# A change to a kernel

A Trainium2 kernel in raw Bass. Each change is traced through the code before it is run; then its result is given, and at the end why.

## The inputs

From the reference program:

~~~python
D_MODEL = 2048
BATCH = 1
SEQ = 256
DEPTH = 2
N_A_LAYERS = DEPTH // 2
N_B_LAYERS = DEPTH - N_A_LAYERS
RWKV_HEAD = 64
RWKV_HEADS = D_MODEL // RWKV_HEAD
D_DECAY_LORA = max(32, int(round(1.8 * D_MODEL ** 0.5 / 32)) * 32)
D_AAA_LORA = max(32, int(round(1.8 * D_MODEL ** 0.5 / 32)) * 32)
D_GATE_LORA = max(32, int(round(0.6 * D_MODEL ** 0.8 / 32)) * 32)
GN_EPS = 64e-5
MOBA_HEAD_DIM = 128
MOBA_HEADS = D_MODEL // MOBA_HEAD_DIM
MOBA_BLOCK = 256
MOBA_TOPK = 3
MOBA_Q_CHUNK = 32
NEG = -1e30
D_FF = ((8 * D_MODEL // 3 + 255) // 256) * 256
ALPHA = (2 * DEPTH) ** 0.25
BETA = (8 * DEPTH) ** -0.25
LN_EPS = 1e-5
kernel_name = "yoco_rwkv7_moba_deepnorm"
_drawn_inputs = setup_inputs
def setup_inputs(seed: int = 0) -> dict:
    key = jax.random.key(seed)
    ks = iter(jax.random.split(key, 40))
    f32 = jnp.float32
    D, F, H, N = D_MODEL, D_FF, RWKV_HEADS, RWKV_HEAD
    A, Bn = N_A_LAYERS, N_B_LAYERS
    HD = MOBA_HEADS * MOBA_HEAD_DIM
    def dense(shape, fan_in, scale=1.0):
        return jax.random.normal(next(ks), shape, f32) * (scale * fan_in ** -0.5)
    def noise(shape, s):
        return jax.random.normal(next(ks), shape, f32) * s
    ratio = jnp.arange(D, dtype=f32) / (D - 1)
    w0_base = -6.0 + 5.0 * ratio ** 0.85 + 0.5
    return {
        "x": jax.random.normal(next(ks), (BATCH, SEQ, D), f32),
        "a_mix": jax.random.uniform(next(ks), (A, 6, D), f32, 0.1, 0.9),
        "a_w_r": dense((A, D, D), D),
        "a_w_k": dense((A, D, D), D),
        "a_w_v": dense((A, D, D), D),
        "a_w_o": dense((A, D, D), D, BETA),
        "a_w0": w0_base[None, :] + noise((A, D), 0.1),
        "a_w1": dense((A, D, D_DECAY_LORA), D, 0.1),
        "a_w2": dense((A, D_DECAY_LORA, D), D_DECAY_LORA, 0.1),
        "a_a0": noise((A, D), 0.1),
        "a_a1": dense((A, D, D_AAA_LORA), D, 0.1),
        "a_a2": dense((A, D_AAA_LORA, D), D_AAA_LORA, 0.1),
        "a_g1": dense((A, D, D_GATE_LORA), D),
        "a_g2": dense((A, D_GATE_LORA, D), D_GATE_LORA),
        "a_k_k": 0.85 + noise((A, D), 0.02),
        "a_k_a": 1.0 + noise((A, D), 0.02),
        "a_r_k": -0.04 + noise((A, H, N), 0.02),
        "a_lnx_w": 1.0 + noise((A, D), 0.02),
        "a_lnx_b": noise((A, D), 0.02),
        "kv_w_k": dense((D, HD), D),
        "kv_w_v": dense((D, HD), D),
        "b_w_q": dense((Bn, D, HD), D),
        "b_w_o": dense((Bn, HD, D), HD, BETA),
        "ffn_w_gate": dense((DEPTH, D, F), D),
        "ffn_w_up": dense((DEPTH, D, F), D),
        "ffn_w_down": dense((DEPTH, F, D), F, BETA),
        "ln1_w": 1.0 + noise((DEPTH, D), 0.02),
        "ln1_b": noise((DEPTH, D), 0.02),
        "ln2_w": 1.0 + noise((DEPTH, D), 0.02),
        "ln2_b": noise((DEPTH, D), 0.02),
    }
def setup_inputs(seed=0):
    import zlib
    import numpy as np
    out = dict(_drawn_inputs(seed))
    spreads = {}
    factors = {'a_w1': 8.0,
     'a_w2': 8.0,
     'a_a0': 5.771,
     'a_a1': 8.0,
     'a_a2': 8.0,
     'a_k_k': 8.0,
     'a_k_a': 8.0,
     'a_r_k': 7.811,
     'a_lnx_w': 8.0,
     'a_lnx_b': 8.0}
    for name, (base, spread) in spreads.items():
        noise = np.random.default_rng([zlib.crc32(name.encode()), seed]).standard_normal(out[name].shape)
        drawn = base * np.exp(spread * noise) if base else spread * noise
        out[name] = __import__('jax').numpy.asarray(drawn.astype(out[name].dtype))
    for name, factor in factors.items():
        out[name] = (out[name] * factor).astype(out[name].dtype)
    return out
~~~

## The kernel

This version passes the check below. Parts that the changes do not touch are left out, as marked.

~~~python
from contextlib import ExitStack
import numpy as np
import concourse.bass as bass
from concourse import mybir
F32 = mybir.dt.float32
F32R = mybir.dt.float32r
ALU = mybir.AluOpType
ACT = mybir.ActivationFunctionType
AX = mybir.AxisListType
P = 128
D = 2048
T = 256
TT = T // P
KT = D // P
NB = 512
# ... lines 16 to 20 left out
RING = 4
# ... lines 22 to 26 left out
CJ = KT // KC
# ... lines 28 to 32 left out
PAIRS = D // P
GROUPS = PAIRS // 2
# ... lines 35 to 52 left out
STEPS = 8
# ... lines 54 to 95 left out
PH = {}
_c = _j = 0
for _name, _jobs, _per in (("proj", 10, CJ), ("wo", NJ, CJ), ("up0", 2 * FB, CJ), ("down0", NJ, CF), ("kvq", 12, CJ),
                           ("ao", NJ, CJ), ("up1", 2 * FB, CJ), ("down1", NJ, CF)):
    assert _c % RING == 0 and _j % 2 == 0
    PH[_name] = (_c, _j)
# ... lines 102 to 104 left out
LANDED = {PH[n][0] + RING + e: e for n in ("up0", "kvq", "up1") for e in range(PLAIN)}
class Count:
    def __init__(self, sem):
        self.sem, self.base, self.n = sem, 0, 0
    def up(self, ins):
        ins.then_inc(self.sem, 1)
# ... lines 111 to 120 left out
def trunk(nc, x, rows, rwkv_rows, lora, w, consts, ln_rows, y):
    with ExitStack() as ctx:
        def sem(name):
            return ctx.enter_context(nc.semaphore(name))
        def sb(name, shape, dt=F32, stack=ctx):
            return stack.enter_context(nc.sbuf_tensor(name, shape, dt))
# ... lines 127 to 134 left out
        bsum = sb("bsum", [P, TT, 2 * PAIRS])
# ... lines 136 to 146 left out
        ident = sb("ident", [P, P])
# ... lines 148 to 150 left out
        with ExitStack() as early:
            big = sb("big", [P, 124 * 256], stack=early)
        with ExitStack() as early:
            held = sb("held", [P, 36 * 256], F32R, stack=early)
        common = sb("common", [P, 36 * 256])
        hThi = sb("hThi", [P, FT, T], F32R)
        hTlo = sb("hTlo", [P, FT, T], F32R)
        ps = ctx.enter_context(nc.psum_tensor("ps", [P, 8, NB], F32))
        def carve(base, at, *shape):
            n = int(np.prod(shape))
            v = base[:, at:at + n]
            if len(shape) == 1:
                return v
            names = "abcd"[:len(shape)]
            return v.rearrange(f"p ({' '.join(names)}) -> p {' '.join(names)}", **{q: n for q, n in zip(names[:-1], shape[:-1])})
        KB = 256
        K_ = carve(big, 0, TT, D)
        L_ = carve(big, 16 * KB, TT, D)
        hw = carve(big, 32 * KB, T)
        ha = carve(big, 33 * KB, T)
        hg = carve(big, 34 * KB, 2, T)
        mtmp = carve(big, 36 * KB, 2, KC, T)
        R_ = carve(big, 40 * KB, TT, D)
        KN_ = carve(big, 56 * KB, TT, D)
        A_ = carve(big, 72 * KB, TT, D)
        xT = carve(big, 88 * KB, KT, T + 1)
        V_ = carve(big, 88 * KB, TT, D)
        xxT = carve(big, 104 * KB + KB // 2, KT, T)
        LK = big[:, 16 * KB:96 * KB].rearrange("p (n x) -> p n x", n=2)
        rowsn = carve(big, 121 * KB, P)
        rowsl = carve(big, 122 * KB, P)
        xn = K_
        w1 = carve(big, 56 * KB, KT, LR)
        a1 = carve(big, 62 * KB, KT, LR)
        g1 = carve(big, 40 * KB, KT, LG)
        mix_w, mix_g = carve(big, 16 * KB, RING2, T), carve(big, 24 * KB, RING2, T)
        mix_a = carve(big, 72 * KB, KT, T)
        warm = carve(big, 36 * KB, T)
        w2 = carve(big, 0, D)
        a2 = carve(big, 8 * KB, D)
# ... lines 191 to 197 left out
        masks = carve(big, 121 * KB, C_CAP - C_TI)
        def mask(at, *shape):
            return carve(masks, at - C_TI, *shape)
        tri_i, ind, eye64 = mask(C_TI, P), mask(C_IND, 2), mask(C_I64, CHUNK)
        mask_lv, mask_ar = mask(C_LM, LEVELS, CHUNK), mask(C_AR, 2 * CHUNK)
        G = [tmp(place, 8 * 4 * CHUNK).rearrange("p (l x t n h c) -> p l x t n h c", l=2, x=2, t=TT, n=2, h=2) for place in ("rec2", "a2t")]
        RI = [tmp(place, 2, 4, 3, CHUNK) for place in ("rec2", "a2t")]
        XT = [tmp(place, 2, 4 * CHUNK) for place in ("rec2", "a2t")]
        X, Z, XS = tmp("rec2", 2, 4 * CHUNK), tmp("rec2", 2, 4 * CHUNK), tmp("rec2", 4 * CHUNK)
        BK = tmp("rec2", 2, 2, TT, P)
        UHW = tmp("a2t", 2, 4, 2, CHUNK)
        MQ = tmp("a2t", 2, 3, P)
        S = tmp("a2t", 2, 3, CHUNK)
        PC = carve(pad_ring, 0, 3, 2, 4)
        y_sq = carve(big, 32 * KB, TT, 2 * P)
        parb, parw = carve(a2t, 28 * KB, 2, 2 * P), carve(a2t, 30 * KB, 2, 2 * P)
        g2p = [tmp("rec2", 2, 2 * P) for _ in range(3)]
        E = carve(big, 36 * KB, 2, TT, 2 * P)
        BH = (A_, K_)
        rk = carve(big, 32 * KB, NB)
        ntmp = carve(big, 36 * KB, TT, NB)
        zf = carve(big, 104 * KB + KB // 2, WHOLE * KC, T)
        rawf = raw[:].rearrange("p s k n -> p s (k n)").rearrange("p s (k n) -> p s k n", k=FK)
        H = carve(common, 0, TT, D)
        Zn = carve(common, 16 * KB, TT, D)
        hF = carve(a2t, KT * T, KT, T)
        gtmp = carve(common, 32 * KB, TT, NB)
        hB = carve(common, 16 * KB, 16, TT, 32)
        hR = carve(common, 20 * KB, 4, 4, TT, 32)
        wb = carve(big, 40 * KB, 2, D)
        wb_last = carve(a2t, 0, 2, D)
        land = carve(big, 88 * KB, PLAIN, KC, NB)
        spare = alo.rearrange("p (s k m) t -> p s k (m t)", s=RING, k=KC)
        done = carve(held, 0, TT, D)
        done_k = [done[:, t, 0:KC * NB].rearrange("p (k n) -> p k n", k=KC) for t in range(TT)]
        held_hi = [spare[:, 0], spare[:, 2], done_k[0], carve(held, 32 * KB, KC, NB)]
        held_lo = [spare[:, 1], spare[:, 3], done_k[1], done[:, :, KC * NB:KC * NB + NB]]
# ... lines 235 to 240 stand in the diff
        PT = [carve(big, (114 + 3 * n) * KB, 2, 3 * P) for n in range(2)]
        cap = carve(big, 120 * KB, 3 * P)
        raw_landed = [sem(f"raw_landed{s}") for s in range(RING)]
        hi_done, split_done, chunk_used = sem("hi_done"), sem("split_done"), sem("chunk_used")
        bank_free = [sem("bank_free0"), sem("bank_free1")]
        x_in = [sem(f"x_in{b}") for b in range(NX)]
        warm_set = sem("warm_set")
        rows_in, lnrows_in, wa2_in, id_in = (sem(n) for n in ("rows_in", "lnrows_in", "wa2_in", "id_in"))
        lora1_in = [sem(f"lora1_in{q}") for q in range(NP)]
        lora1_step = sem("lora1_step")
        xt_made, xt_copied, xx_done, rows_made = (
            sem(n) for n in ("xt_made", "xt_copied", "xx_done", "rows_made"))
        lmix_done, lora1_made, lora1_copied, ones_set, lora2_made, lora2_copied = (
            sem(n) for n in ("lmix_done", "lora1_made", "lora1_copied", "ones_set", "lora2_made", "lora2_copied"))
        mix_done, mixhi_done, act_ready = sem("mix_done"), sem("mixhi_done"), sem("act_ready")
        dve_step = sem("dve_step")
        masks_in, h0_in, wb_in, cap_in = (sem(n) for n in ("masks_in", "h0_in", "wb_in", "cap_in"))
        cum_made, cum_read, decay_done, nat_done = (sem(n) for n in ("cum_made", "cum_read", "decay_done", "nat_done"))
        pc_made, pc_set = sem("pc_made"), sem("pc_set")
        ix_set, iz_made, iz_set, ixt_made, ixt_set, first_set, moved = (
            sem(n) for n in ("ix_set", "iz_made", "iz_set", "ixt_made", "ixt_set", "first_set", "moved"))
        y_centred, y_squared = sem("y_centred"), sem("y_squared")
        names = ("tr_made arT_set bkT_set g_made g_set av_made av_set uhw_made uhw_set "
                 "post_made s_made s_set y_made y_set")
        lq = [{n: sem(f"lane{s}_{n}") for n in names.split()} for s in range(2)]
        zz_done, idle_set, y_normed, pool_step = (sem(n) for n in ("zz_done", "idle_set", "y_normed", "pool_step"))
        parb_in, parw_in = ([sem(f"{n}{s}") for s in range(2)] for n in ("parb_in", "parw_in"))
        g2_in = [sem(f"g2_in{s}") for s in range(3)]
        bonus_set, last_z = sem("bonus_set"), sem("last_z")
        npar_in, rk_in, sq_asked, sq_done = (sem(n) for n in ("npar_in", "rk_in", "sq_asked", "sq_done"))
        fill_landed = [sem(f"fill_landed{s}") for s in range(RING)]
        fill_used, fill_copied = sem("fill_used"), sem("fill_copied")
        ix_turned, xt_kept = sem("ix_turned"), sem("xt_kept")
        nk_done = sem("nk_done")
        gate_made, gate_kept = sem("gate_made"), sem("gate_kept")
        z_tr, z_tr_done = sem("z_tr"), sem("z_tr_done")
        zt_kept, zhi_done, w_used = sem("zt_kept"), sem("zhi_done"), sem("w_used")
        tile_done = sem("tile_done")
        var_set, root_set, half_set = (sem(n) for n in ("var_set", "root_set", "half_set"))
        xhat_done, ln_tr, ln_aff, ln_hi, h_done = (sem(n) for n in ("xhat_done", "ln_tr", "ln_aff", "ln_hi", "h_done"))
        h_blocked, h_landed, hhi_done, hlo_done = (sem(n) for n in ("h_blocked", "h_landed", "hhi_done", "hlo_done"))
# ... lines 282 to 287 stand in the diff
            def chunk(c, s, src):
                if not isinstance(c, int) or c >= RING:
                    sp.wait_ge(split_done, c - (RING - 1))
                sp.dma_start(raw[:, s], src.rearrange("(k p) n -> p k n", p=P)).then_inc(raw_landed[s], 16)
            def stream(c0, mats, kt, col):
                for n, m in enumerate(mats):
                    for j in range(kt // KC):
                        c = n * (kt // KC) + j
                        chunk(c0 + c, c % RING, m[j * KC * P:(j + 1) * KC * P, col])
            def stream_first(c0, m, done):
                for ch in range(CJ):
                    rows = m[ch * KC * P:(ch + 1) * KC * P, 0:NB]
                    if c0 + ch in LANDED:
                        s = ch % RING
                        sp.wait_ge(raw_landed[s], (c0 // RING + 1) * 16)
                        sp.wait_ge(chunk_used, done)
                        sp.dma_start(land[:, ch - RING], rows.rearrange("(k p) n -> p k n", p=P)).then_inc(raw_landed[s], 16)
                    else:
                        chunk(c0 + ch, ch % RING, rows)
            def stream_next(c0, m, cs):
                for ch in range(CJ):
                    rows = m[ch * KC * P:(ch + 1) * KC * P, cs]
                    if ch < PLAIN:
                        sp.wait_ge(chunk_used, c0 - CJ + ch + 1)
                        sp.wait_ge(raw_landed[ch], ((c0 + ch) // RING) * 16)
                        sp.dma_start(raw[:, ch], rows.rearrange("(k p) n -> p k n", p=P)).then_inc(raw_landed[ch], 16)
                    else:
                        chunk(c0 + ch, ch % RING, rows)
            def blocks(c0, mats, kt, n, n0=0):
                per = len(mats) * kt // KC
                if per % RING:
                    with sp.Fori(0, n // 2) as i:
                        for b in range(2):
                            for j in range(kt // KC):
                                c = b * (kt // KC) + j
# ... lines 323 to 326 left out
                else:
                    with sp.Fori(0, n) as i:
                        stream(i * per + c0, mats, kt, bass.ds(i * NB + n0 * NB, NB))
# ... lines 330 to 371 left out
            stream_first(PH["kvq"][0], w["kv_k"], PH["kvq"][0] - RING)
            stream_next(PH["kvq"][0] + CJ, w["kv_k"], slice(NB, 2 * NB))
            blocks(PH["kvq"][0] + 2 * CJ, [w["kv_k"]], KT, NJ - 2, 2)
            for n, m in enumerate(("kv_v", "q")):
                blocks(PH["kvq"][0] + (n + 1) * NJ * CJ, [w[m]], KT, NJ)
# ... lines 377 to 391 left out
        def _(pool):
# ... lines 393 to 473 left out
                    load_b(g)
            for g in range(2, 4):
                finish(g)
                load_w(g + 2)
            bonus(GROUPS - 2)
            for g in range(4, GROUPS - 2):
                finish(g)
                load_w(g + 2)
            bonus(GROUPS - 1)
            finish(GROUPS - 2)
            pool.wait_ge(lq[0]["post_made"], GROUPS)
            wait_aside(6, lq[1]["post_made"], GROUPS)
            pool.wait_ge(chunk_used, PH["wo"][0] + RING)
            nc.gpsimd.dma_start(H, xv).then_inc(h0_in, 16)
            lnw = lambda n: ln_rows[n // 2, n % 2].partition_broadcast(P)
            def load_wb(n, ready, value):
                pool.wait_ge(ready, value)
                nc.gpsimd.dma_start(wb, lnw(n)).then_inc(wb_in, 16)
            def root(n, t):
                pool.wait_ge(var_set, n * TT + t + 1)
                nc.gpsimd.tensor_tensor(rstd[:, t:t + 1], var[:, t:t + 1], small[:, 0:1], ALU.pow).then_inc(root_set, 1)
            load_wb(0, z_tr, KT // KC)
            nc.gpsimd.memset(small[:, 0:1], -0.5).then_inc(half_set, 1)
            pool.wait_ge(half_set, 1)
            def turn_hidden(i):
                pool.wait_ge(h_blocked, i + 1)
                for a in range(4):
                    for q in range(4):
                        nc.gpsimd.dma_start(hR[32 * q:32 * (q + 1), a], hB[32 * a:32 * (a + 1), 4 * q:4 * (q + 1)]).then_inc(h_landed, 16)
            for t in range(TT):
                root(0, t)
            for i in range(FB):
                turn_hidden(i)
            root(1, 0)
# ... lines 508 to 514 stand in the diff
                turn_hidden(i)
            pool.wait_ge(chunk_used, PH["down1"][0])
            nc.gpsimd.dma_start(wb_last, lnw(3)).then_inc(wb_in, 16)
            for t in range(TT):
                root(3, t)
        def half(n):
            return slice(n * CHUNK, (n + 1) * CHUNK)
        @block.tensor
        def _(pe):
            mm, tr = nc.tensor.matmul, nc.tensor.transpose
            def chunk(c, ch, parity, kt, hi, lo):
                s = (ch + (CF * parity if kt == FT else 0)) % RING
                pe.wait_ge(split_done, c + (ch + 1))
                for k2 in range(KC):
                    k = ch * KC + k2
                    for t in range(TT):
                        o, tok = ps[:, 2 * parity + t, :], slice(t * P, (t + 1) * P)
                        mm(o, hi[:, k, tok], whi[:, s, k2, :], start=(k == 0), stop=False)
                        mm(o, hi[:, k, tok], wlo[:, s, k2, :], start=False, stop=False)
                        last = mm(o, lo[:, k, tok], whi[:, s, k2, :], start=False, stop=(k == kt - 1))
                last.then_inc(chunk_used, 1)
            def job(c, u, parity, kt, hi, lo):
                pe.wait_ge(bank_free[parity], u + 1)
                for ch in range(kt // KC):
                    chunk(c, ch, parity, kt, hi, lo)
            def last_job(c, u, kt, hi, lo):
                per = kt // KC
                kept = 2 * RING if c + per == CHUNKS else RING
                pe.wait_ge(bank_free[1], u + 1)
                for ch in range(per - kept):
                    chunk(c, ch, 1, kt, hi, lo)
                for t in range(TT):
                    tok = slice(t * P, (t + 1) * P)
                    for ch in range(per - kept, per):
                        s = (ch + (CF if kt == FT else 0)) % RING
# ... lines 550 to 552 left out
                        for k2 in range(KC):
                            k = ch * KC + k2
                            mm(ps[:, 2 + t, :], hi[:, k, tok], wh[:, k2, :], start=False, stop=False)
                            mm(ps[:, 2 + t, :], hi[:, k, tok], wl[:, k2, :], start=False, stop=False)
                            last = mm(ps[:, 2 + t, :], lo[:, k, tok], wh[:, k2, :], start=False, stop=(k == kt - 1))
# ... lines 558 to 561 left out
            def last_two(c, j, kt, hi, lo):
                job(c, j // 2, 0, kt, hi, lo)
                last_job(c + kt // KC, j // 2, kt, hi, lo)
            def first_job(c, u, ready, ready0):
                pe.wait_ge(bank_free[0], u + 1)
# ... lines 567 to 569 left out
            def jobs(c0, j0, n, kt, hi, lo):
                per = kt // KC
                with pe.Fori(0, n // 2) as i:
                    for b in range(2):
                        job(i * (2 * per) + (c0 + b * per), i + j0 // 2, b, kt, hi, lo)
            def x_turned(g):
# ... lines 576 to 578 left out
                for k2 in range(KC):
                    for t in range(TT):
                        k = g * KC + k2
                        last = tr(ps[:, g % 3, k2 * T + t * P:k2 * T + (t + 1) * P], xn[:, t, k * P:(k + 1) * P], ident[:])
                last.then_inc(xt_made, 1)
            def lora_step(k):
# ... lines 585 to 588 left out
                w = mm(ps[0:LR, 4, 0:T], w1[:, k, :], mix_w[:, k % RING2, :], start=(k == 0), stop=last)
                pe.wait_ge(lmix_done, 3 * k + 2)
                a = mm(ps[0:LR, 5, 0:T], a1[:, k, :], mix_a[:, k, :], start=(k == 0), stop=last)
# ... lines 592 to 595 left out
                for m in range(2):
                    g = mm(ps[:, 6 + m, 0:T], g1[:, k, m * P:(m + 1) * P], mix_g[:, k % RING2, :], start=(k == 0), stop=last)
                g.then_inc(lora1_made if last else lora1_step, 1)
            def warm_up(n):
                for _ in range(n):
                    mm(ps[:, 7, 0:T], warm[:, 0:P], warm, start=True, stop=True)
# ... lines 602 to 606 left out
            tr(ps[:, 3, 0:6 * KT], rowsn[0:6 * KT], ident[0:6 * KT, 0:6 * KT]).then_inc(rows_made, 1)
# ... lines 608 to 610 left out
            for k in range(KT):
# ... lines 612 to 614 left out
                if k == 1:
                    pe.wait_ge(lnrows_in, 16)
                    pe.wait_ge(bank_free[0], 1)
                    tr(ps[:, 3, 0:P], rowsl, ident[:]).then_inc(rows_made, 1)
            pe.wait_ge(xt_copied, KT // KC)
            for b in range(2):
                pe.wait_ge(bank_free[b], 1)
            pe.wait_ge(wa2_in, 64)
            pe.wait_ge(ones_set, 2)
            for n in range(2 * NJ):
# ... lines 625 to 629 left out
                for t in range(TT):
                    last = mm(ps[:, LORA_BANKS[n % 3] + t, :], h[0:LR + 1, t * P:(t + 1) * P],
# ... lines 632 to 638 left out
            def decays(g):
# ... lines 640 to 642 left out
                mm(ps[:, 4], tri_i, L_[:, :, cs], start=True, stop=True).then_inc(cum_made, 1)
            def transposes_of(g):
# ... lines 645 to 647 left out
                for a in range(2):
                    for t in range(TT):
                        j = 2 * a + t
                        last = tr(ps[:, 2, j * P:(j + 1) * P], E[:, 0, t, a * P:(a + 1) * P], ident[:])
                last.then_inc(pc_made, 1)
                for a, q in enumerate(lq):
# ... lines 654 to 658 left out
                    for t in range(TT):
                        tr(arT[:, 0, t], KN_[:, t, pairs], ident[:])
                        tr(arT[:, 1, t], R_[:, t, pairs], ident[:])
                    for n in range(2):
                        for t in range(TT):
                            last = tr(bkT[:, n, t], BH[n][:, t, pairs], ident[:])
                    last.then_inc(q["tr_made"], 1)
            def products(g, a):
# ... lines 667 to 669 left out
                for x in range(2):
                    for t in range(TT):
                        for u in range(2):
                            for h in range(2):
                                last = mm(ps[half(u), 4 + 2 * a + h, (x * TT + t) * P:(x * TT + t + 1) * P], BK[half(h), a, x, t, half(u)],
# ... lines 675 to 683 left out
            def values(g):
# ... lines 685 to 688 left out
                crossed(lambda j, h, t, a, u, v: mm(B_of(a)[v, half(j)], G[g % 2][u, a, 1, t, 0, h], V_[u, t, columns(g, a, h)],
# ... lines 690 to 696 left out
            def inner(g, l):
# ... lines 698 to 700 left out
                quarters(lambda j, h, t, a, u, v: mm(ps[v, a, half(j)], G[g % 2][u, a, 0, t, 0, h], X[u, a, half(j)],
                                                     start=True, stop=True)).then_inc(iz_made, 1)
            def outer(g, l):
# ... lines 704 to 710 left out
                quarters(lambda j, h, t, a, u, v: mm(ps[u, 2 * a, (1 - a) * T + j * CHUNK:(1 - a) * T + (j + 1) * CHUNK], Z[v, a, half(j)],
                                                     XS[v, half(j)] if a else XT[g % 2][v, 0, half(j)],
                                                     start=True, stop=True)).then_inc(ixt_made, 1)
            def solutions(g):
# ... lines 715 to 717 left out
                crossed(lambda j, h, t, a, u, v: mm(B_of(a)[v, j * P:(j + 1) * P], XT[g % 2][u, a, half(j)], LK[u, :, t * D + at(g, a, h):t * D + at(g, a, h) + HD],
                                                    start=True, stop=True), "uhw_made")
            def chunks_of(g, a):
# ... lines 721 to 725 left out
                for t, u in ((1, 0), (0, 1)):
                    for h in range(2):
                        mm(bank[u][half(h), 2 * P:2 * P + CHUNK], UHW[half(u), a, h * TT + t, 1], own[half(u), a, 0, t, 1, h],
                           start=True, stop=False, skip_group_check=True)
                    for h in range(2):
                        mm(bank[u][half(h), 2 * P + CHUNK:3 * P], UHW[half(u), a, h * TT + t, 1], A_[half(u), t, columns(g, a, h)],
                           start=False, stop=False, skip_group_check=True)
                def entering(x, t, u, h):
                    to = P if t == 0 else P + CHUNK
                    rhs = V_[half(u), t, columns(g, a, h)] if x else UHW[half(u), a, h * TT + t, 0]
                    mm(bank[u][half(h), to:to + CHUNK], BH[x][half(u), t, columns(g, a, h)], rhs, start=False, stop=False, skip_group_check=True)
                for x in (1, 0):
# ... lines 738 to 740 left out
                    for h in range(2):
                        entering(x, 1, 0, h)
                        if x:
                            mm(bank[1][half(h), 3 * P:3 * P + CHUNK], UHW[half(1), a, h * TT + 1, 1], own[half(1), a, 0, 1, 1, h],
                               start=False, stop=False, skip_group_check=True)
                local(g, a, 0).then_inc(q["post_made"], 1)
            def local(g, a, cross):
                own = G[g % 2]
                for t in range(TT):
                    for x in (1, 0):
                        for u in range(2):
                            h = u ^ cross
                            rhs = V_[half(u), t, columns(g, a, h)] if x else UHW[half(u), a, h * TT + t, 0]
                            last = mm(ps[half(u), 4 + 2 * a + h, half(t)], own[half(u), a, x, t, 1, h], rhs,
                                      start=False, stop=False, skip_group_check=True)
                return last
            def state(g, c, aside=None):
                def entering(a, c):
                    t, u = c // 2, c % 2
                    for h in range(2):
                        last = mm(ps[half(u), 4 + 2 * a + h, half(t)], MQ[half(h), a, (1, 0, 2)[c - 1], half(0)], S[half(h), a, c - 1],
                                  start=False, stop=False, skip_group_check=True)
                    return last
                for a in (1, 0):
# ... lines 765 to 775 left out
                    for h in range(2):
                        last = mm(ps[half(h), 4 + 2 * a + c % 2, at:at + CHUNK], MQ[half(h), a, 2 - c, half(1)], S[half(h), a, c - 1],
                                  start=False, stop=False, skip_group_check=True)
                    last.then_inc(q["s_made"], 1)
# ... lines 780 to 782 left out
            def fill(n):
                for _ in range(n):
# ... lines 785 to 789 left out
                    if kind == "gate":
# ... lines 791 to 793 left out
                        last = mm(ps[:, 3, t * T:(t + 1) * T], hg[:, k, t * P:(t + 1) * P], g2p[g % 3][:, k],
# ... lines 795 to 797 left out
                    else:
# ... lines 799 to 803 left out
                        last = mm(ps[:, 3, t * T:(t + 1) * T], xxT[:, k, t * P:(t + 1) * P], rawf[:, s, k % FK],
# ... lines 805 to 808 left out
            def z_turned(g, bank):
# ... lines 810 to 813 left out
                for k2 in range(KC):
                    for t in range(TT):
                        k = g * KC + k2
                        last = tr(ps[:, bank, k2 * T + t * P:k2 * T + (t + 1) * P], R_[:, t, k * P:(k + 1) * P], ident[:])
                last.then_inc(z_tr, 1)
            part = [0]
            def out_parts(n):
                for _ in range(n):
# ... lines 822 to 825 left out
                    last = mm(ps[:, t, :], zf[:, KC * g + k2, t * P:(t + 1) * P], raw[:, g, k2, :], start=(g == 0 and k2 == 0), stop=False)
# ... lines 827 to 899 left out
            for b in range(2):
                pe.wait_ge(bank_free[b], 6)
# ... lines 902 to 934 left out
            def z_chunk(e):
                b, ch = ZOUT[e]
                if ch == 0:
                    pe.wait_ge(bank_free[b], j // 2 + 1)
                pe.wait_ge(z_tr_done, ZMADE[ch])
                pe.wait_ge(split_done, c + e + 1)
                for k2 in range(KC):
                    k = ch * KC + k2
                    for t in range(TT):
                        o, tok, s = ps[:, 2 * b + t, :], slice(t * P, (t + 1) * P), e % RING
                        mm(o, ahi[:, k, tok], whi[:, s, k2, :], start=(b == 1 and k == 0), stop=False)
                        mm(o, ahi[:, k, tok], wlo[:, s, k2, :], start=False, stop=False)
                        last = mm(o, alo[:, k, tok], whi[:, s, k2, :], start=False, stop=(k == KT - 1))
# ... lines 948 to 953 left out
            def normed_job(n, name):
                c, j = PH[name]
                def turned(t, b):
# ... lines 957 to 959 left out
                    for k2 in range(4):
                        k = 4 * b + k2
                        last = tr(ps[:, 4 + b, k2 * P:(k2 + 1) * P], Zn[:, t, k * P:(k + 1) * P], ident[:])
                    last.then_inc(ln_tr, 1)
                def plain(t, ch):
# ... lines 965 to 967 left out
                    for k2 in range(KC):
                        k = ch * KC + k2
                        last = mm(ps[:, t, :], hF[:, k, tok], raw[:, ch, k2, :], start=(k == 0), stop=False)
# ... lines 971 to 974 left out
                pe.wait_ge(bank_free[0], j // 2 + 1)
                for ch in range(PLAIN):
                    plain(0, ch)
                for b in range(NJ):
                    turned(1, b)
                for ch in range(PLAIN):
                    plain(1, ch)
                for ch in range(PLAIN, CJ):
                    pe.wait_ge(ln_hi, n * CJ + ch - PLAIN + 1)
                    chunk(c, ch, 0, KT, ahi, alo)
                pe.wait_ge(ln_hi, (n + 1) * CJ)
                job(c + CJ, j // 2, 1, KT, ahi, alo)
            def ffn(layer):
                c0, j0 = PH[f"up{layer}"]
                u0 = layer * FB
                normed_job(2 * layer, f"up{layer}")
                with pe.Fori(0, FB - 1) as i:
                    job(i * (2 * CJ) + (c0 + 2 * CJ), i + (j0 // 2 + 1), 0, KT, ahi, alo)
                    job(i * (2 * CJ) + (c0 + 3 * CJ), i + (j0 // 2 + 1), 1, KT, ahi, alo)
                c, j = PH[f"down{layer}"]
                pe.wait_ge(hlo_done, u0 + FB - 1)
                pe.wait_ge(bank_free[0], j // 2 + 1)
                for ch in range(CF):
                    if ch == CF - KC:
                        pe.wait_ge(hlo_done, u0 + FB)
                    chunk(c, ch, 0, FT, hThi, hTlo)
                job(c + CF, j // 2, 1, FT, hThi, hTlo)
                last_two(c + 2 * CF, j + 2, FT, hThi, hTlo)
            ffn(0)
            normed_job(1, "kvq")
            jobs(PH["kvq"][0] + 2 * CJ, PH["kvq"][1] + 2, 6, KT, ahi, alo)
            c, j = PH["kvq"][0] + 2 * NJ * CJ, PH["kvq"][1] + 2 * NJ
            job(c, j // 2, 0, KT, ahi, alo)
            def heads_tr(i):
                pe.wait_ge(bank_free[i // 2 % 2], (j + i // 2) // 2 + 2)
                if i >= 2:
# ... lines 1011 to 1027 stand in the diff
                if i + 1 < STEPS:
                    pe.wait_ge(qkt_set, i + 2)
                for h in range(2):
                    for n in range(3):
                        last = tr(ps[:, 4 + h, n * P:(n + 1) * P], Sm[i % 2][:, h, n * P:(n + 1) * P], ident[:])
                last.then_inc(pt_made, 1)
            def heads_out(i):
                pe.wait_ge(pt_set, i + 1)
                if i + 1 < STEPS:
                    pe.wait_ge(s_read, i + 2)
                else:
                    pe.wait_ge(olo_set, i)
                pt = PT[i % 2]
                for h in range(2):
                    hs = slice((2 * i + h) * P, (2 * i + h + 1) * P)
                    mm(ps[:, 6 + h, 0:T], Vn[:, 0, hs], pt[:, h, 0:2 * P], start=True, stop=False, skip_group_check=True)
                    last = mm(ps[:, 6 + h, P:T], Vn[:, 1, hs], pt[:, h, 2 * P:3 * P], start=False, stop=True, skip_group_check=True)
                last.then_inc(o_made, 1)
            def out_chunk(e):
                b, ch = OUT[e]
                if ch == 0:
                    pe.wait_ge(bank_free[b], PH["ao"][1] // 2 + 1)
                pe.wait_ge(olo_set, ch + 1)
                pe.wait_ge(split_done, PH["ao"][0] + e + 1)
                for k2 in range(KC):
                    k = ch * KC + k2
                    for t in range(TT):
                        o, tok, s = ps[:, 2 * b + t, :], slice(t * P, (t + 1) * P), e % RING
                        mm(o, ahi[:, k, tok], whi[:, s, k2, :], start=(k == 0), stop=False)
                        mm(o, ahi[:, k, tok], wlo[:, s, k2, :], start=False, stop=False)
                        last = mm(o, alo[:, k, tok], whi[:, s, k2, :], start=False, stop=(k == KT - 1))
                last.then_inc(chunk_used, 1)
            def linear(p, n):
                b, ch = p // 2 + 1, p % 2 * 4 + n
                if ch == 0:
                    pe.wait_ge(bank_free[b % 2], (j + b) // 2 + 1)
# ... lines 1064 to 1075 left out
            for p in range(6, STEPS):
# ... lines 1077 to 1086 left out
            probs_tr(STEPS - 1)
            out_chunk(10)
            heads_out(STEPS - 1)
# ... lines 1090 to 1095 left out
        def _(act):
# ... lines 1097 to 1108 left out
            nc.scalar.dma_start(ident[:], consts[:, C_ID:C_ID + P]).then_inc(id_in, 16)
            nc.scalar.dma_start(rowsn[0:6 * KT], rows).then_inc(rows_in, 16)
            nc.scalar.dma_start(rowsl, ln_rows.rearrange("a b n (k p) -> (a b n k) p", p=P)).then_inc(lnrows_in, 16)
            for g in range(KT // KC):
                act.wait_ge(xt_made, g + 1)
                nc.scalar.copy(xT[:, g * KC:(g + 1) * KC, 1:T + 1], ps[:, g % 3, :].rearrange("p (k t) -> p k t", k=KC)).then_inc(xt_copied, 1)
                if g == 0:
                    act.wait_ge(rows_made, 1)
                    nc.scalar.copy(mixT[:], ps[:, 3, 0:6 * KT]).then_inc(bank_free[0], 1)
                elif g == 3:
                    act.wait_ge(rows_made, 2)
                    nc.scalar.copy(lnT[:], ps[:, 3, 0:P]).then_inc(bank_free[1], 1)
            split_hi(0, 0, RING - 1)
            A(nsmall[:, 1:2], ident[:, 0:1], ACT.Tanh)
# ... lines 1123 to 1129 left out
            A(nsmall[:, 0:1], ident[:, 0:1], ACT.Sigmoid)
# ... lines 1131 to 1139 left out
            def project(c0, n, dst, col=0):
                with act.Fori(0, n // 2) as i:
                    for b in range(2):
                        split_hi(i * (2 * CJ) + (c0 + b * CJ + RING), i * (2 * CJ // RING) + (c0 + b * CJ + RING) // RING, CJ)
                        act.wait_ge(chunk_used, i * (2 * CJ) + (c0 + (b + 1) * CJ))
                        nc.scalar.copy(dst[:, :, bass.ds(i * (2 * NB) + (col + b * NB), NB)], ps[:, 2 * b:2 * b + 2, :]).then_inc(bank_free[b], 1)
# ... lines 1146 to 1156 left out
            def evacuate(c0, b, dst):
                act.wait_ge(chunk_used, c0 + (b + 1) * CJ)
                nc.scalar.copy(dst[:, :, b * NB:(b + 1) * NB], ps[:, 2 * (b % 2):2 * (b % 2) + 2, :]).then_inc(bank_free[b % 2], 1)
# ... lines 1160 to 1185 left out
            act.wait_ge(bank_free[0], 6)
            act.wait_ge(bank_free[1], 6)
# ... lines 1188 to 1326 left out
            def quiet_jobs(c0, n, kt):
                per = kt // KC
# ... lines 1329 to 1347 left out
            def held_out():
                act.wait_ge(bank_free[0], (PH["down1"][1] + NJ - 2) // 2 + 2)
# ... lines 1350 to 1355 left out
            def ffn(layer):
# ... lines 1357 to 1364 left out
                A(gtmp, ps[:, 0:2, :], ACT.Silu).then_inc(bank_free[0], 1)
                split_hi(c0 + RING + CJ, c0 // RING + 1 + CJ // RING, CJ)
                act.wait_ge(h_done, (1 if layer == 0 else 3) * TT)
                with act.Fori(0, FB - 1) as i:
# ... lines 1369 to 1373 left out
                    A(gtmp, ps[:, 0:2, :], ACT.Silu).then_inc(bank_free[0], 1)
# ... lines 1375 to 1382 left out
            norm_affine(1, PH["kvq"][0])
            c = PH["kvq"][0]
            split_hi(c + RING, c // RING + 1, CJ + 6)
            act.wait_ge(h_done, 2 * TT)
            for b in range(2):
# ... lines 1388 to 1390 left out
                nc.scalar.copy(Kn[:, :, b * NB:(b + 1) * NB], ps[:, 2 * b:2 * b + 2, :]).then_inc(bank_free[b], 1)
            project(c + 2 * CJ, 2, Kn, 2 * NB)
            project(c + NJ * CJ, NJ, Vn)
            q0 = c + 2 * NJ * CJ
            def keep_q(b):
                act.wait_ge(chunk_used, q0 + (b + 1) * CJ)
                nc.scalar.copy(Qn[:, :, b * NB:(b + 1) * NB], ps[:, 2 * (b % 2):2 * (b % 2) + 2, :]).then_inc(bank_free[b % 2], 1)
# ... lines 1398 to 1420 left out
            for p in range(STEPS):
# ... lines 1422 to 1443 left out
            keep_pt(STEPS - 1)
            split_hi(c + 2, 0, 1)
            keep_out(STEPS - 1)
# ... lines 1447 to 1451 left out
        def _(dve):
# ... lines 1453 to 1469 left out
            def split_lo(c, n, s0=0):
                for ch in range(n):
                    s = (s0 + ch) % RING
                    dve.wait_ge(hi_done, c + (ch + 1))
                    src = land[:, LANDED[c + ch]] if isinstance(c, int) and c + ch in LANDED else raw[:, s]
                    V.tensor_tensor(wlo[:, s], src, whi[:, s].bitcast(F32), ALU.subtract).then_inc(split_done, 1)
# ... lines 1476 to 1482 left out
            for k in range(KT):
# ... lines 1484 to 1487 left out
                if k == 0:
                    dve.wait_ge(bank_free[0], 1)
# ... lines 1490 to 1494 left out
            split_lo(0, RING - 1)
# ... lines 1496 to 1508 left out
            def normalise(n, part):
# ... lines 1510 to 1518 left out
                if part == 0:
                    dve.wait_ge(bank_free[n % 2], 2 + n // 2)
# ... lines 1521 to 1537 left out
            def bonus(n):
                cs = slice(n * NB, (n + 1) * NB)
                dve.wait_ge(bank_free[n % 2], 4 + n // 2)
# ... lines 1541 to 1548 left out
            def quiet(c0, n, kt=KT):
                per = kt // KC
                with dve.Fori(0, n // 2) as i:
                    split_lo(i * (2 * per) + (c0 + RING), 2 * per)
            def splits(c0, b, asides, n=4):
                for part in range(n):
                    split_lo(c0 + b * CJ + RING + 2 * part, 2, 2 * part % RING)
# ... lines 1556 to 1559 left out
            def splits_and_mix(n, m):
                for g in range(CJ):
                    split_lo(n * NJ * CJ - CJ + RING + g, 1, g % RING)
# ... lines 1563 to 1571 left out
            split_lo(RING - 1, 1, RING - 1)
# ... lines 1573 to 1622 left out
            def state(g, c):
                at = P if c == 1 else P + CHUNK
                for a in (1, 0):
                    q = lq[a]
                    dve.wait_ge(q["s_made"], 2 * g + c)
# ... lines 1628 to 1724 left out
            split_lo(c, 1)
            group_norm(GROUPS - 1, 0)
            group_norm(GROUPS - 1, 1)
            split_lo(c + 1, 1, 1)
            z_lo(6, z_bank(6))
            split_lo(c + 2, 1, 2)
            for g in range(WHOLE):
                z_lo(g, zf[:, KC * g:KC * (g + 1)])
            for n in range(2, 6):
                split_lo(c + n + 1, 1, (n + 1) % RING)
                group_norm(GROUPS - 1, n)
            dve.wait_ge(y_normed, GROUPS)
            split_lo(c + 7, 1, 7 % RING)
            finish(GROUPS - 1)
            split_lo(c + 8, 5)
            z_lo(7, z_bank(5))
            def residual(c0, kt, n):
                per = kt // KC
# ... lines 1743 to 1750 left out
                for b in range(NJ):
# ... lines 1752 to 1764 left out
                    V.scalar_tensor_tensor(out=Zn[:, :, cs], in0=H[:, :, cs], scalar=ALPHA, in1=ps[:, 2 * (b % 2):2 * (b % 2) + 2, :],
                                           op0=ALU.mult, op1=ALU.add).then_inc(bank_free[b % 2], 1)
                    dve.wait_ge(bank_free[b % 2], (c_jobs[n] + b) // 2 + 2)
                    for t in range(TT):
                        V.bn_stats(stats[:, t, b, :], Zn[:, t, cs])
            def last_block(c0, kt, n, t):
                c_next = c0 + NJ * kt // KC - (WHOLE if n == 0 else 0)
# ... lines 1772 to 1782 left out
                else:
                    ins.then_inc(bank_free[1], 1)
                    dve.wait_ge(bank_free[1], (c_jobs[n] + NJ - 1) // 2 + 2)
# ... lines 1786 to 1803 left out
            def norm(n, c_prev, kt, c0):
                for t in range(TT):
                    last_block(c_prev, kt, n, t)
# ... lines 1807 to 1812 left out
                split_lo(c0 + PLAIN, 1, PLAIN)
                split_act(n, PLAIN)
                split_lo(c0 + RING - 1, 1, RING - 1)
                split_act(n, RING - 1)
                for g in range(RING, CJ):
                    split_act(n, g)
                    split_lo(c0 + g, 1, g % RING)
# ... lines 1820 to 1829 left out
            def natural_and_split(n, c0):
                c = c0 + CJ
                for t in range(TT):
                    for j in range(2):
                        split_lo(c, 2, c % RING)
                        natural(n, t, j)
                        c += 2
                split_lo(c, c0 + RING + 2 * CJ - c, c % RING)
            def ffn(layer):
                c0, j0 = PH[f"up{layer}"]
                u0 = layer * FB
                def multiply(c_end, up_seen):
                    dve.wait_ge(bank_free[0], up_seen)
                    dve.wait_ge(chunk_used, c_end)
                    V.tensor_tensor(gtmp, gtmp, ps[:, 2:4, :], ALU.mult).then_inc(bank_free[1], 1)
                    dve.wait_ge(bank_free[1], up_seen)
                    for t in range(TT):
                        last = V.transpose(hB[:, :, t], gtmp[:, t].rearrange("p (q i f) -> p q f i", q=4, f=4))
                    last.then_inc(h_blocked, 1)
                def hidden_lo(i, f0):
                    dve.wait_ge(hhi_done, i + 1)
                    V.tensor_tensor(hTlo[:, f0, :].rearrange("p f (t a j) -> p f t a j", t=TT, a=4), hR.rearrange("p a f t j -> p f t a j"),
                                    hThi[:, f0, :].bitcast(F32).rearrange("p f (t a j) -> p f t a j", t=TT, a=4),
                                    ALU.subtract).then_inc(hlo_done, 1)
                natural_and_split(2 * layer, c0)
                with dve.Fori(0, FB - 1) as i:
                    c = i * (2 * CJ) + (c0 + 2 * CJ)
                    multiply(c, i + (j0 // 2 + 2))
                    split_lo(c + RING, CJ)
                    hidden_lo(i + u0, bass.ds(i * 4, 4))
                    split_lo(c + (RING + CJ), CJ)
                multiply(c0 + FB * 2 * CJ, j0 // 2 + FB + 1)
                split_lo(PH[f"down{layer}"][0] + RING, BEHIND)
                hidden_lo(u0 + FB - 1, slice((FB - 1) * 4, FB * 4))
            residual(PH["wo"][0], KT, 0)
            norm(0, PH["wo"][0], KT, PH["up0"][0])
            ffn(0)
# ... lines 1867 to 1873 stand in the diff
            def keep_qkt(i):
# ... lines 1875 to 1881 stand in the diff
                if i >= 2:
                    dve.wait_ge(pt_made, i - 1)
                V.tensor_tensor(sm, ps[:, 6:8, 0:3 * P], cap.unsqueeze(1).broadcast_to([P, 2, 3 * P]), ALU.min).then_inc(s_read, 1)
                dve.wait_ge(s_read, i + 1)
                V.tensor_reduce(mx[:, 0], sm[:, :, 0:P], AX.X, ALU.max)
                then(V.tensor_reduce(mx[:, 1], sm[:, :, P:3 * P], AX.X, ALU.max))
                V.tensor_scalar(mx, mx, NEG / SCALE, -SCALE, ALU.max, ALU.mult).then_inc(nm_set, 1)
            def norm_probs(i):
                sm, rs = Sm[i % 2], asm[i % 2][:, 2]
                dve.wait_ge(p_set, i + 1)
                then(V.reciprocal(rs, asm[i % 2][:, 1]))
                V.tensor_tensor(sm[:, :, 0:P], sm[:, :, 0:P], rs[:, 0].unsqueeze(2).broadcast_to([P, 2, P]), ALU.mult)
                V.tensor_tensor(sm[:, :, P:3 * P], sm[:, :, P:3 * P], rs[:, 1].unsqueeze(2).broadcast_to([P, 2, 2 * P]),
                                ALU.mult).then_inc(p_normed, 1)
            def out_lo(i):
                dve.wait_ge(ohi_set, i + 1)
                V.tensor_tensor(alo[:, 2 * i:2 * i + 2], okept[:, i] if i < KEPT else ps[:, 6:8, 0:T],
                                ahi[:, 2 * i:2 * i + 2].bitcast(F32), ALU.subtract).then_inc(olo_set, 1)
            split_lo(q0 + RING, CJ)
            dve.wait_ge(cap_in, 16)
            for p in range(STEPS):
                at = CJ + 4 * p
                keep_qkt(p)
                ahead(at)
                if p == 5:
                    out_lo(0)
                ahead(at + 1)
                if p == 5:
                    out_lo(1)
                ahead(at + 2)
                maxima(p)
                if p == 5:
                    out_lo(2)
                norm_probs(p)
                ahead(at + 3)
# ... lines 1917 to 1922 left out
            out_lo(STEPS - 1)
# ... lines 1924 to 1965 left out
~~~

## The check

Each version is built for the chip and then run in the instruction-level simulator with its race detector on. The run must end, and the outputs must be finite and agree with the reference within bounds. A version can fail by a data race, a semaphore race, a deadlock, NaN or inf, wrong values, a read of memory that it has not written, or a refusal by the build. The simulator fills memory that was never written with NaN and refuses most reads of bytes that still belong to an earlier tile.

## Change 1, to the kernel above

~~~diff
--- before.py
+++ after.py
@@ -235,6 +235,8 @@
         Kn = carve(big, 40 * KB, TT, D)
         Vn = carve(big, 56 * KB, TT, D)
         Qn = carve(big, 72 * KB, TT, D)
+        KB_ = carve(common, 16 * KB, 4, 2 * PAIRS // 2, TT * 32)
+        KT_ = carve(big, 40 * KB, 4, 2 * PAIRS // 2, TT, 32)
         okept = carve(big, 88 * KB, KEPT, 2, T)
         QKT = [carve(big, (100 + 4 * n) * KB, 2, 4 * P) for n in range(2)]
         Sm = [carve(big, (108 + 3 * n) * KB, 2, 3 * P) for n in range(2)]
@@ -282,6 +284,7 @@
         qk_tr, qkt_set, s_made, nm_set, p_set, p_normed, pt_made, pt_set, o_made, o_kept, ohi_set, olo_set, s_read = (
             sem(n) for n in ("qk_tr", "qkt_set", "s_made", "nm_set", "p_set", "p_normed", "pt_made", "pt_set", "o_made", "o_kept", "ohi_set", "olo_set", "s_read"))
         y_out = sem("y_out")
+        k_blocked, k_landed = sem("k_blocked"), sem("k_landed")
         block = ctx.enter_context(nc.Block())
         @block.sync
         def _(sp):
@@ -508,7 +511,12 @@
             load_wb(1, chunk_used, PH["kvq"][0])
             root(1, 1)
             nc.gpsimd.dma_start(cap, consts[:, C_CAP:C_END]).then_inc(cap_in, 16)
-            load_wb(2, qk_tr, STEPS)
+            pool.wait_ge(k_blocked, 1)
+            for a in range(4):
+                for q in range(4):
+                    nc.gpsimd.dma_start(KT_[32 * q:32 * (q + 1), a].rearrange("p h t j -> p (h t j)"),
+                                        KB_[32 * a:32 * (a + 1), q].rearrange("p h x -> p (h x)")).then_inc(k_landed, 16)
+            load_wb(2, s_made, STEPS)
             for t in range(TT):
                 root(2, t)
             for i in range(FB, 2 * FB):
@@ -1011,17 +1019,20 @@
                     pe.wait_ge(pt_set, i - 1)
                 for h in range(2):
                     hs = slice((2 * i + h) * P, (2 * i + h + 1) * P)
-                    for n in range(4):
-                        last = tr(ps[:, 4 + h, n * P:(n + 1) * P], (Qn, Kn)[n // 2][:, n % 2, hs], ident[:])
+                    for t in range(TT):
+                        last = tr(ps[:, 4 + h, t * P:(t + 1) * P], Qn[:, t, hs], ident[:])
                 last.then_inc(qk_tr, 1)
             def scores(i):
                 pe.wait_ge(qkt_set, i + 1)
+                if i == 0:
+                    pe.wait_ge(k_landed, 256)
                 if i >= 2:
                     pe.wait_ge(o_kept if i - 2 < KEPT else olo_set, i - 1)
                 qkt = QKT[i % 2]
                 for h in range(2):
-                    mm(ps[:, 6 + h, 0:P], qkt[:, h, 0:P], qkt[:, h, 2 * P:3 * P], start=True, stop=True)
-                    last = mm(ps[:, 6 + h, P:3 * P], qkt[:, h, P:2 * P], qkt[:, h, 2 * P:4 * P], start=True, stop=True)
+                    kt = KT_[:, :, 2 * i + h].rearrange("p a t j -> p t a j")
+                    mm(ps[:, 6 + h, 0:P], qkt[:, h, 0:P], kt[:, 0], start=True, stop=True)
+                    last = mm(ps[:, 6 + h, P:3 * P], qkt[:, h, P:2 * P], kt, start=True, stop=True)
                 last.then_inc(s_made, 1)
             def probs_tr(i):
                 pe.wait_ge(p_normed, i + 1)
@@ -1867,7 +1878,17 @@
             residual(PH["down0"][0], FT, 1)
             norm(1, PH["down0"][0], FT, PH["kvq"][0])
             natural_and_split(1, PH["kvq"][0])
-            quiet(PH["kvq"][0] + 2 * CJ, 6)
+            quiet(PH["kvq"][0] + 2 * CJ, 4)
+            v2 = PH["kvq"][0] + 6 * CJ
+            for b in range(2):
+                dve.wait_ge(bank_free[b], (PH["kvq"][1] + 2) // 2 + 2)
+            for ch in range(CJ):
+                t, b = ch % 2, ch // 2
+                split_lo(v2 + RING + ch, 1, ch)
+                last = V.transpose(KB_.rearrange("p q h (t j) -> p q h t j", t=TT)[:, :, 4 * b:4 * (b + 1), t],
+                                   Kn[:, t, b * NB:(b + 1) * NB].rearrange("p (h q i) -> p q h i", h=4, q=4))
+            last.then_inc(k_blocked, 1)
+            split_lo(v2 + RING + CJ, CJ)
             q0 = PH["kvq"][0] + 2 * NJ * CJ
             def ahead(at):
                 split_lo(q0 + at + RING, 1, at % RING)
@@ -1875,7 +1896,7 @@
                 dve.wait_ge(qk_tr, i + 1)
                 if i >= 2:
                     dve.wait_ge(s_made, i - 1)
-                V.tensor_copy(QKT[i % 2], ps[:, 4:6, :]).then_inc(qkt_set, 1)
+                V.tensor_copy(QKT[i % 2][:, :, 0:T], ps[:, 4:6, 0:T]).then_inc(qkt_set, 1)
             def maxima(i):
                 sm, mx = Sm[i % 2], asm[i % 2][:, 0]
                 dve.wait_ge(s_made, i + 1)
~~~

### Trace

1. Hunks in order.
 - Names: `KB_` is carved from `common` at 16 KB, `KT_` from `big` at 40 KB.
 - Semaphores: `k_blocked` and `k_landed` are added.
 - Pool queue: a wait on `k_blocked`, 16 DMAs from `KB_` to `KT_`, and `load_wb(2, ...)` now waits on `s_made` instead of `qk_tr`.
 - PE: `heads_tr` turns only Q into banks 4 and 5. `scores` takes K from `KT_` after `k_landed` 256.
 - DVE: `quiet` drops from 6 jobs to 4; eight splits with eight `V.transpose` of `Kn` into `KB_` follow, then CJ more splits.
 - `keep_qkt` copies only columns 0:T.

2. Sizes. `mtmp` is 2·KC·T at 36 KB with `R_` at 40 KB, consistent with KC = 2, so CJ = 8; D/NB gives NJ = 4. PAIRS = 16, so `KB_` is 4·16·64 = 4096 words = 16 KB, in `common` 16..32 KB of 36. `KT_` is 4·16·2·32 = 4096 words, `big` 40..56 KB. No new allocation is made; both are views. The printed semaphores sum to roughly 136 plus the small NX and NP lists, so two more stay below the 256 on the core, of which some are reserved.

3. What shares those bytes? `big` is released before `common`, `hThi` and `hTlo` are taken, and 36+44+44 = 124 KB, so these evidently overlay `big`. `KB_` then lies on `Zn`/`hB`/`hR` and `big` 16..32; `KT_` lies on `Kn`, on `wb`, and on part of `hThi`. `Qn` (72), `Vn` (56), `okept` (88), `QKT` (100) and `H` (0..16) are disjoint from both. Each overlay needs an order; those with `Zn`, layer 0's `hB`/`hR`, `Kn` and `wb` are taken below.

4. Splits on DVE. Before: `quiet(c+2CJ, 6)` splits chunks c+20 to c+67. Now `quiet(..., 4)` covers c+20 to c+51. With v2 = c+48, `split_lo(v2 + RING + ch, 1, ch)` covers c+52 to c+59, and `split_lo(v2 + RING + CJ, CJ)` covers c+60 to c+67. The next call starts at q0+4 = c+68. No gap and no repeat. Slots: c is a multiple of RING, so chunk c+52+ch sits in slot ch%4, which is what s0 = ch gives. For ch = 0, 5, 7 the slots are 0, 1, 3. `LANDED` keys of this phase are c+4 onward for PLAIN entries only, so none of these integers takes the `land` source.

5. Are all of `Kn`'s bytes written when DVE reads them? `job` waits `bank_free[b] >= u + 1` before job u, so the count before K's first pair is j0/2+1. Act's copies of jobs 0 and 1 bring each to j0/2+2, and `project(c + 2 * CJ, 2, Kn, 2 * NB)` brings each to j0/2+3. The new wait is (j0+2)//2+2 = j0/2+3 on both banks. All four blocks of `Kn` are therefore copied. Later increments come from Act in the V jobs, in the same order on one engine, so the threshold is met by one known increment per bank.

6. Can that wait hang? At that point DVE has split through c+51, while K's last job ends at chunk c+31. PE, Act and the sync queue need nothing further from DVE to finish job 3. It closes.

7. `Zn` under `KB_`: PE transposes `Zn` in `normed_job(1)` before K's jobs, and the DVE wait comes through Act's wait on `chunk_used` of those jobs. PE matmuls finish in program order by the Trainium skill's TensorE page, so those reads are past. The `natural` step is DVE's own, and Act waits `h_done` 2·TT before copying into `Kn`, so its results are signalled too. `hB`/`hR` traffic of layer 0 ended before `down0`. The bodies of `natural` and `split_act` are left out; no printed line reads `Zn` later in this phase.

8. The transposes. ch = 0: t 0, b 0; ch = 3: t 1, b 1; ch = 7: t 1, b 3. All eight (t, b) pairs occur once. Input view is [P, q 4, h 4, i 32] with strides 32, 128, 1; output is [P, 4, 4, 32] with strides 1024, 64, 1. Both run q outer, h inner. The engine transposes 32×32 blocks, as the VectorE page says, so KB_[32a+i, q, h, 32t+j] = Kn[token 128t+32a+j, column 128h+32q+i]. It is one fp32 SBUF input and an SBUF output, with three free dims; the `hB` transpose has the same kind of input view.

9. The DMAs. Pool waits `k_blocked` 1, set by the last transpose; VectorE is a strict FIFO and a datapath that one instruction leaves before the next starts, so the last completion covers earlier reads. Destination partitions 32q.., slot a; source partitions 32a.., slot q; each is [32, 1024] and contiguous. KT_[32q+i, a, h, t, j] is then K's dimension 32q+i for token 128t+32a+j. Partitions are taken from dim 0 alone on both sides. Sixteen DMAs at 16 give 256, so `k_landed` 256 is the complete total, not a partial count. GpSimd issues them; SBUF to SBUF with no cast.

10. Does a DMA overwrite `Kn` early? All reads of `Kn` in the printed code are now the eight DVE transposes; `heads_tr` reads `Qn` only. Act's writes of `Kn` precede via `bank_free`. The left-out part of `linear` is not visible; its weights and operands as printed concern the Q job.

11. `scores`: `kt` = `KT_[:, :, 2i+h]` viewed as [P, t, a, j], token order 128t+32a+j. `kt[:, 0]` gives 128 columns into 0:P; the full `kt` gives 256 into P:3P, as before. The right operand has dims 2·4·32 with one partition dim. Is a flat output with a many-dimensional moving operand accepted? `solutions` already pairs `LK[u, :, ...]` of two free dims with a flat slice; here there are three free dims, within the three step pairs beyond the partition that a 4-D operand holds. Both operands are F32. Steps 15 and 7 address heads 2i+h up to 15, in range.

12. `QKT` upper half is no longer written. `scores` now reads 0:P and P:2P only, which `heads_tr` fills at t = 0 and 1 and `keep_qkt` copies, so nothing unwritten is read. Bank 4 and 5 waits are unchanged.

13. `wb` over `KT_`: `load_wb(2, s_made, STEPS)`. Each `scores(i)` adds 1, so 8 means the last matmul that reads `KT_` has ended; the matmul on h = 0 ended before it. The former `qk_tr` condition would not have covered this, and it is replaced. `load_wb(1)` data are read before `h_done`, hence before `Kn`.

14. `Zn` written again in the `ao` residual over `KB_`: DMA reads end before PE passes `k_landed`, then `s_made`, which DVE waits on in `maxima`. Ordered.

15. Hang through Pool: before the `k_blocked` wait stand root(1, 1) and `cap`, both fed by norm 1. DVE sets `k_blocked` in the V phase without needing attention. PE stops at `scores(0)` only until the DMAs land, and Pool needs nothing from PE there. No cycle.

16. Weighing. No fault is found. The riskiest access is the DMA landing in `KT_` on top of `Kn` while `wb` later lands there as well; `pool.wait_ge(k_blocked, 1)` and `load_wb(2, s_made, STEPS)` close it. What remains open is the build's acceptance of the three-dim moving operand and the left-out lines. The forecast is a pass.

Verdict before the run: it passes the check (chance of passing: 85 in 100).

### Result

The version passed the check. It also gave the right result on a Trainium2 chip.

## Why change 1 passed

A near version failed with a data race:

~~~text
RaceCondition: Single-core race (core 0)
READ(big) without proper synchronization with prior op WRITE(big) that updates wb_in to 48, but this READ only waited on wb_in >= 32. The prior op is SDMA packets on SWDGE queue 0 (qPoolDynamic) engines 0,1,2,3,4,5,6,7,8,9,10,11,12,13,14,15 (#237 on engine 0).
Prior Instruction I-2317 :  PL DMACopy wait:S[qk_tr]>=8 out=[dt.float32@big_set+10240:[[31744, 128], [1, 4096]]] in=[dt.float32@ln_rows_set+8192:[[0, 128], [1, 4096]]] queue=qPoolDynamic mode=Copy oob_is_err=True cce_op=AluOpType.bypass single_packet=False ant_dge_precooked=False  update:S[wb_in]+=16
[cut]
~~~

From that version to this one:

~~~diff
--- before.py
+++ after.py
@@ -517,5 +517,5 @@
                     nc.gpsimd.dma_start(KT_[32 * q:32 * (q + 1), a].rearrange("p h t j -> p (h t j)"),
                                         KB_[32 * a:32 * (a + 1), q].rearrange("p h x -> p (h x)")).then_inc(k_landed, 16)
-            load_wb(2, qk_tr, STEPS)
+            load_wb(2, s_made, STEPS)
             for t in range(TT):
                 root(2, t)
~~~

The riskiest place is `big` from 40 KB, where `KT_` and `wb` (`carve(big, 40 * KB, 2, D)`, 4096 words) cover exactly the same bytes. The change moves the PE's last read of K from the transposes in `heads_tr` to the matmuls in `scores`. The old guard `load_wb(2, qk_tr, STEPS)` only says that the transposes are done, and those now read `Qn` alone. In this version `load_wb(2, s_made, STEPS)` waits for eight increments, one from the last matmul of each `scores(i)`. The Trainium skill's TensorE page says matmuls complete in program order, so every read of `KT_` is over before `wb` lands.

The near version differs in that one line. Its message names the load as `wait:S[qk_tr]>=8`, writing `big_set+10240`, which is 40 KB in four-byte words (40 · 256), 4096 words long, with `wb_in` going to 48: the third load. A later read of `big` had waited only for `wb_in >= 32`. The reading instruction is cut off; it is likely a `scores` matmul on `KT_`, since nothing there orders the matmuls of the last step before the DMA. In the kernel before the change `qk_tr` was sufficient, because the transposes were the last reads of `Kn`.

The trace in hindsight. The forecast was right, and step 13 decided it: it names `s_made` as the cover for `KT_` and says that `qk_tr` "would not have covered this", which the near version's race bears out.

Step 11 has a false reference: "Steps 15 and 7 address heads 2i+h up to 15". Step 15 treats Pool's waits and step 7 treats `Zn`; the head range follows from i up to 7 and h up to 1, giving 15.

Some smaller statements are also wrong, without harm to the forecast. Step 7 puts the transposes of `Zn` before K's jobs and the end of layer 0's `hB`/`hR` traffic before `down0`. In fact `normed_job(1, "kvq")` is itself K's first two jobs, with `turned(1, b)` after `plain(0, ch)`, and the last `hlo_done` is awaited inside the first job of `down0`, at `ch == CF - KC`; both still end before the first transpose into `KB_`. Step 9 says that one VectorE instruction leaves the datapath before the next starts, but the VectorE page says that a next op which is not held starts earlier; the step also speaks only of reads, while the DMAs need the earlier writes of `KB_` as well. Step 15 says that `cap` is fed by norm 1, but its DMA has no wait of its own and only stands behind `root(1, 1)` in the queue.

Step 3's overlay of `common` and `hThi` on `big` was inferred from released stacks; steps 7 and 10 rested partly on left-out bodies. The run settles the doubt in step 16 about the three-dim moving operand: it built and ran, and gave the right result on the chip.

To carry over. When a change moves the last read of a buffer to a later instruction, recheck every wait that guards a later overwrite of those bytes, including DMA loads into another carve of the same range, and make sure that what it waits for shows the new last reader done.
